# A change to a kernel

A Trainium2 kernel in raw Bass. Each change is traced through the code before it is run; then its result is given, and at the end why.

## The inputs

From the reference program:

~~~python
D_MODEL = 1024
BATCH = 1
SEQ = 2048
DEPTH = 2
GRID_W = 64
CTX_LEN = 256
D_MIX = 1024
FOUR_GROUPS = 4
FOUR_DIM = 64
D_FOUR = FOUR_GROUPS * FOUR_DIM
NA_HEADS = 6
NA_HEAD_DIM = 64
D_NA = NA_HEADS * NA_HEAD_DIM
NA_KH = 8
NA_KW = 16
GLA_HEADS = 4
GLA_DK = 48
GLA_DV = 96
D_GLA_K = GLA_HEADS * GLA_DK
D_GLA_V = GLA_HEADS * GLA_DV
GLA_RANK = 16
GLA_TAU = 16.0
GLA_CHUNK = 64
ROPE_BASE = 10000.0
EPS = 1e-6
IN_SIZES = (D_FOUR, D_FOUR, D_NA, D_NA, D_NA, D_NA, D_GLA_K, D_GLA_K, D_GLA_V, D_GLA_V, GLA_RANK, GLA_RANK)
D_IN = sum(IN_SIZES)
IN_SPLITS = tuple(int(s) for s in np.cumsum(IN_SIZES)[:-1])
_first_inputs = first_inputs
_narrow_inputs = first_inputs
DEPTH_2 = 1
N_HEADS = 8
HEAD_DIM = 64
ATTN_WIDTH = N_HEADS * HEAD_DIM
DILATIONS = ((128, 1), (512, 4), (2048, 16))
BLK = 128
ROPE_THETA = 10000.0
GMLP_GROUPS = 4
GMLP_WIDTH = D_MODEL // 2
GMLP_GROUP_DIM = GMLP_WIDTH // GMLP_GROUPS
CHUNK = 128
IN_COLS = 4 * ATTN_WIDTH + 3 * GMLP_WIDTH
def setup_inputs(seed=0):
    out = dict(first_inputs(seed))
    for name, value in second_inputs(seed + 1).items():
        if name != "x":
            out[name + "_2"] = value
    return out
def setup_inputs(seed=0):
    import zlib
    import numpy as np
    out = dict(_drawn_inputs(seed))
    spreads = {}
    factors = {'ctx': 3.016,
     'q_norm_2': 8.0,
     'k_norm_2': 8.0,
     'ln_v_g_2': 5.587,
     'ln_v_b_2': 6.109,
     'b_spatial_2': 2.918,
     'g_ple_2': 2.861,
     'b_ple_gate_2': 2.991}
    for name, (base, spread) in spreads.items():
        noise = np.random.default_rng([zlib.crc32(name.encode()), seed]).standard_normal(out[name].shape)
        drawn = base * np.exp(spread * noise) if base else spread * noise
        out[name] = __import__('jax').numpy.asarray(drawn.astype(out[name].dtype))
    for name, factor in factors.items():
        out[name] = (out[name] * factor).astype(out[name].dtype)
    return out
~~~

## The kernel

This version passes the check below. Parts that the changes do not touch are left out, as marked.

~~~python
import math
import numpy as np
import concourse.bass as bass
from concourse import mybir
from contextlib import contextmanager
F32 = mybir.dt.float32
F32R = mybir.dt.float32r
I32 = mybir.dt.int32
ALU = mybir.AluOpType
ACT = mybir.ActivationFunctionType
AX = mybir.AxisListType
D = 1024
# ... lines 13 to 15 left out
NT = LT // 128
NX = LX // 128
# ... lines 18 to 23 left out
KH, KW = 8, 16
GH, GDK, GDV, RANK, CH = 4, 48, 96, 16, 64
NCH = LT // CH
# ... lines 27 to 38 left out
    def sb(self, name, shape, dt=F32):
        return self.nc.alloc_sbuf_tensor(f"{self.name}_{name}", list(shape), dt)
# ... lines 41 to 61 left out
    def __init__(self, P, nc, area, src, eps, stored=None):
# ... lines 63 to 88 left out
def ada_phase(nc, io, keep, tokens):
    with phase(nc, "ada") as P:
# ... lines 91 to 101 left out
        with nc.Block() as block:
# ... lines 103 to 133 left out
            def _(dve):
# ... lines 135 to 142 left out
                nc.vector.tensor_scalar(arow[:, D:2 * D], arow[:, D:2 * D], 1.0, None, ALU.add).then_inc(rows_ok, 1)
# ... lines 144 to 155 left out
class Rotation:
# ... lines 157 to 164 left out
        self.bank = bank
        self.at = {n: r for r, n in enumerate(n for n, (c, a, b) in enumerate(blocks) if c in self.chunks and a < LX)}
# ... lines 167 to 175 left out
    def turn(self, pe, n, z):
# ... lines 177 to 181 left out
        self.nc.tensor.matmul(self.bank[r % 2][:, :], self.perm[:, :], z[:, :], start=True, stop=True).then_inc(self.rot_mm, 1)
    def dve(self, dve, n, a, z):
# ... lines 184 to 193 left out
        nc.vector.tensor_tensor(z[:, :], z[:, :], t[:, :], ALU.add).then_inc(self.rot_ok, 1)
class Modulation:
# ... lines 196 to 279 left out
    def row(self, dve, j):
# ... lines 281 to 284 left out
        self.nc.vector.tensor_tensor(self.grow[:, :], self.rows[0:2, :], self.brow[:, :], ALU.add).then_inc(self.row_ok, 1)
# ... lines 286 to 306 left out
class TokenTurn:
# ... lines 308 to 362 left out
    def act(self, act, h):
        for kk in (1, 3):
# ... lines 365 to 370 left out
            act.activation(self.hT.hi[:, 2 * kk:2 * kk + 2, self.cols(h)], self.tm[1 + kk // 2], ACT.Copy).then_inc(self.hi_act, 1)
# ... lines 372 to 383 left out
def norm_project_cm(P, nc, tokens, hT, ident, scale_of, shift_of, normed, ahead, w, dst, ends, area, rotation, mod=None):
# ... lines 385 to 405 left out
    with nc.Block() as block:
        @block.sync
        def _(sp):
# ... lines 409 to 423 left out
            def store(n):
                c, a, b = blocks[n]
                if n in rotation.at:
                    sp.wait_ge(rotation.rot_ok, rotation.at[n] + 1)
# ... lines 428 to 430 left out
            for n, (c, a, b) in enumerate(blocks):
# ... lines 432 to 437 left out
                elif n == first[c] and c + 1 == NC:
                    sp.wait_ge(rotation.rot_ok, len(rotation.at))
# ... lines 440 to 515 left out
        def _(dve):
# ... lines 517 to 523 left out
            def evac(h):
                for kk in (0, 2):
# ... lines 526 to 528 left out
                    for j in range(2):
                        k = 2 * kk + j
                        nc.vector.tensor_scalar(tm[0][:, j, :], tp[0][:, 256 * j:256 * (j + 1)], scale_of(k, h // 2), shift_of(k, h // 2), ALU.mult, ALU.add)
                    dve.drain().then_inc(tp_dve, 1)
                    k2 = slice(2 * kk, 2 * kk + 2)
# ... lines 534 to 548 left out
            for n, (c, a, b) in enumerate(blocks):
# ... lines 550 to 562 left out
                if n - 1 in rotation.at:
# ... lines 564 to 569 left out
        def _(act):
            def evac(h):
                for kk in (1, 3):
# ... lines 573 to 579 left out
                    act.activation(hT.hi[:, 2 * kk:2 * kk + 2, cols(h)], tm[1 + kk // 2], ACT.Copy).then_inc(hi_act, 1)
# ... lines 581 to 584 left out
            for n, (c, a, b) in enumerate(blocks):
                if n + 2 < NH:
                    evac(n + 2)
                if n % 2:
# ... lines 589 to 591 left out
                    act.activation(zo[n % 4][:, 0:b - a], acc[n % 4][:, 0:b - a], ACT.Copy).then_inc(ev_act, 1)
# ... lines 593 to 599 left out
class DecaySums:
    def __init__(self, P, nc, l, io, tiles):
# ... lines 602 to 604 left out
        self.bank = [P.ps(f"dbank{j}") for j in range(4)]
        (self.c_in, self.z_in, self.g_mm, self.g_ev, self.ln_ok, self.b_ok, self.b_out) = [P.sem(n) for n in (
            "dc_in", "dz_in", "dg_mm", "dg_ev", "dln_ok", "db_ok", "db_out")]
        self.at = {sum(tiles[:c]) + 3 * j + 1: 5 * c + j for c in range(4) for j in range(5)}
# ... lines 609 to 620 left out
        for hh in range(2):
# ... lines 622 to 625 left out
        hh, d, a, w = self.place(u)
# ... lines 627 to 630 left out
    def pe(self, pe, u):
# ... lines 632 to 639 left out
        for j in range(4):
            last = self.nc.tensor.matmul(self.bank[j][:, 0:w], self.wa[32 * j:32 * j + RANK, :], self.z[32 * j:32 * j + RANK, 0:w], start=True, stop=True)
        last.then_inc(self.g_mm, 1)
    def act(self, act, u):
        hh, d, a, w = self.place(u)
# ... lines 645 to 648 left out
        act.activation(g, self.bank[u % 4][:, 0:w], ACT.Identity, bias=self.ba[:, 2 * d + hh:2 * d + hh + 1]).then_inc(self.g_ev, 1)
# ... lines 650 to 655 left out
    def dve(self, dve, u):
        hh, d, a, w = self.place(u)
# ... lines 658 to 661 left out
        if d == 0:
            nc.vector.tensor_tensor_scan(g, self.start[:, 0:w], s, 0.0, ALU.mult, ALU.add).then_inc(self.b_ok, 1)
        else:
            nc.vector.tensor_tensor_scan(g[:, ::-1], self.start[:, 0:w], s[:, ::-1], 0.0, ALU.mult, ALU.add).then_inc(self.b_ok, 1)
    def finished(self, sp):
        sp.wait_ge(self.b_out, 16 * 20)
def project_tm(P, nc, hT, first, w, dst, widths, funcs, tiles, heads=None, spatial=None, decays=None, turn=None):
    n_chunks, width = len(funcs), max(widths)
    at = [sum(tiles[:c]) for c in range(n_chunks + 1)]
# ... lines 671 to 677 left out
    units = {n: u for u, n in enumerate(at[c] + t for c in range(n_chunks) if funcs[c] is None for t in range(tiles[c]))}
    mm_ok, ev = [P.sem(s) for s in ("tmm_ok", "tev")]
    with nc.Block() as block:
        @block.sync
        def _(sp):
# ... lines 683 to 693 left out
            for c in range(n_chunks):
# ... lines 695 to 699 left out
                for t in range(tiles[c]):
                    n = at[c] + t
                    if turn and c == 0 and t % 2 == 0 and t // 2 + 2 < turn.NH:
                        turn.load(sp, t // 2 + 2)
                    if decays and n - 2 in decays.at:
                        decays.store(sp, decays.at[n - 2])
# ... lines 706 to 712 left out
            total = at[n_chunks]
# ... lines 714 to 718 left out
        def _(pe):
# ... lines 720 to 722 left out
            for c in range(n_chunks):
                for t in range(tiles[c]):
                    n = at[c] + t
                    if decays and n in decays.at:
                        decays.pe(pe, decays.at[n])
                    if n >= 3:
                        pe.wait_ge(ev, n - 2)
                    for k in range(KC):
# ... lines 731 to 737 left out
                        if t == tiles[c] - 1:
                            last.then_inc(k_used, 1)
                    pe.drain().then_inc(mm_ok, 1) if t == tiles[c] - 1 else last.then_inc(mm_ok, 1)
        @block.vector
        def _(dve):
            def split(c):
                dve.wait_ge(w_in, 16 * (c + 1))
                for k in range(KC):
                    if c >= 1:
                        dve.wait_ge(k_used, KC * (c - 1) + k + 1)
                    s = slice(0, widths[c])
# ... lines 749 to 755 left out
            for c in range(n_chunks):
# ... lines 757 to 759 left out
                for t in range(tiles[c]):
                    if turn and c == 0 and t % 2 == 0 and t // 2 + 1 < turn.NH:
                        turn.dve(dve, t // 2 + 1)
                    if t == tiles[c] - 1 and c + 1 < n_chunks:
                        split(c + 1)
                    n = at[c] + t
                    if decays and n in decays.at:
                        decays.dve(dve, decays.at[n])
# ... lines 768 to 772 left out
        def _(pool):
            def split(c):
                for k in range(1, KC, 2):
                    pool.wait_ge(hi_ok, KC * c + k + 1)
                    s = slice(0, widths[c])
# ... lines 778 to 781 left out
            for c in range(n_chunks):
                for t in range(tiles[c]):
                    if turn and c == 0 and t % 2 == 0 and t // 2 + 1 < turn.NH:
                        turn.pool(pool, t // 2 + 1)
                    if t == tiles[c] - 1 and c + 1 < n_chunks:
                        split(c + 1)
                    n = at[c] + t
# ... lines 789 to 791 left out
        def _(act):
            if turn:
                turn.act(act, 0)
            for c in range(n_chunks):
                for t in range(tiles[c]):
                    n = at[c] + t
# ... lines 798 to 808 left out
                    if decays and n in decays.at:
                        decays.act(act, decays.at[n])
                    if spatial and c == n_chunks - 1:
                        spatial.act(act, t)
class Neighbourhood:
    def __init__(self, P, last):
        self.last = last
# ... lines 816 to 848 left out
    def bias(self, nc, dve):
# ... lines 850 to 853 left out
        nc.vector.tensor_tensor(t2[:, :, :, :].rearrange("p h r c -> p (h r) c"), t2[:, :, :, :].rearrange("p h r c -> p (h r) c"),
                                self.cmask[:, None, :].to_broadcast([128, NA_H * 15, GRID]), ALU.add)
# ... lines 856 to 861 left out
def fourier_phase(nc, l, io, keep, na):
    with phase(nc, f"four{l}") as P:
# ... lines 864 to 874 left out
        fx_in, w_in, d1_in, d2_in, w2_mm, w2_ok, ab_mm, ab_dve, ab_act, y_mm, y_ev, o_mm, o_ev = [P.sem(s) for s in (
            "fx_in", "w_in", "d1_in", "d2_in", "w2_mm", "w2_ok", "ab_mm", "ab_dve", "ab_act", "y_mm", "y_ev",
            "o_mm", "o_ev")]
# ... lines 878 to 883 left out
        NO = 16 if na.last else 16 + 2
        with nc.Block() as block:
# ... lines 886 to 921 left out
            def _(pe):
# ... lines 923 to 950 left out
                for n in range(NO):
# ... lines 952 to 964 left out
                    last.then_inc(o_mm, 1)
            @block.vector
            def _(dve):
# ... lines 968 to 974 left out
                for n in range(NO):
                    dve.wait_ge(o_mm, n + 1)
# ... lines 977 to 980 left out
            def _(act):
                for t in range(1, NAB, 2):
                    act.wait_ge(ab_mm, t + 1)
                    act.activation(ab[:, t, :], acc[3][:, :], ACT.Copy).then_inc(ab_act, 1)
                for t in range(N2):
# ... lines 986 to 988 left out
                    act.activation(yo[t % 4][:, :], acc[4 + t % 2][:, :], ACT.Copy).then_inc(y_ev, 1)
def neighbourhood_phase(nc, l, io, keep, na, pre):
    with phase(nc, f"na{l}") as P:
# ... lines 992 to 1001 left out
        ops, otp = P.ps("ops"), P.ps("otp")
# ... lines 1003 to 1005 left out
        tiles = []
        for i in range(ROWS // 2):
            w0 = min(max(2 * i - 4, 0), ROWS - KH)
            inner = 2 <= i < ROWS // 2 - 2
            tiles.append((128 * i, w0, 9 if inner else 8, w0 - 2 * i + 7, inner))
        for i in range(0 if na.last else LC // 128):
            tiles.append((LX + 128 * i, 0, 0, 0, False))
        units = [(i, h) for i in range(len(tiles)) for h in range(NA_H)]
# ... lines 1014 to 1017 left out
        def key_tiles(i):
            _, w0, nr, _, _ = tiles[i]
# ... lines 1020 to 1025 left out
        with nc.Block() as block:
            @block.sync
            def _(sp):
                sp.dma_start(v[:, :, :], io["ztm"][:, 1024:1024 + D_NA].rearrange("(t p) c -> p t c", p=128)).then_inc(v_in, 16)
                for i, t in enumerate(tiles):
# ... lines 1031 to 1034 left out
                for j in range(2):
                    sp.wait_ge(o_out[j], 16 * (len(tiles) // 2))
            @block.tensor
            def _(pe):
                def score_pair(p):
                    i, c = units[2 * p][0], units[2 * p][1] // 2
                    tok, w0, nr, _, _ = tiles[i]
# ... lines 1042 to 1066 left out
                def values(p):
# ... lines 1068 to 1073 left out
                    for m, (bk, j, _, _, vt) in enumerate(ks):
                        for h in range(2):
                            last = nc.tensor.matmul(otp[64 * h:64 * h + 64, 0:128],
                                                    v[:, vt, (2 * c + h) * 64:(2 * c + h + 1) * 64], pt[p % 2][:, h, 4 * bk + j, :],
                                                    start=(m == 0), stop=(m == len(ks) - 1), skip_group_check=True)
                    last.then_inc(pv_mm, 1)
                def back(p):
# ... lines 1081 to 1084 left out
                    nc.tensor.transpose(ops[:, c * 128:(c + 1) * 128], ot[p % 2][:, :], keep["ident"][:, :]).then_inc(back_mm, 1)
# ... lines 1086 to 1102 left out
            def _(dve):
                def softmax_max(n):
                    i, h = units[n]
                    _, _, nr, b0, inner = tiles[i]
# ... lines 1107 to 1111 left out
                    if inner:
                        nc.vector.tensor_tensor_reduce(out=ss[:, 0:wl + 256], in0=ps[:, 0:wl + 256], in1=ti[:, h, :], scale=-1.0,
                                                       scalar=HIGHEST, op0=ALU.add, op1=ALU.min, accum_out=m[:, 1:2]).then_inc(m_ok, 1)
                        return
                    if nr:
                        bias = t2[:, h, b0:b0 + nr, :].rearrange("p r c -> p (r c)")
                        nc.vector.tensor_tensor_reduce(out=ss[:, 0:wl], in0=ps[:, 0:wl], in1=bias, scale=-1.0, scalar=HIGHEST,
                                                       op0=ALU.add, op1=ALU.min, accum_out=m[:, 0:1])
# ... lines 1120 to 1122 left out
                def probs_out(n):
# ... lines 1124 to 1127 left out
                    if tiles[i][2]:
# ... lines 1129 to 1131 left out
                def out(i):
# ... lines 1133 to 1138 left out
                    nc.vector.tensor_tensor(o[i % 2][:, :].rearrange("p (h d) -> p h d", d=64),
                                            ops[:, 0:D_NA].rearrange("p (h d) -> p h d", d=64),
# ... lines 1141 to 1157 left out
            def _(act):
                def exps(n):
                    i, h = units[n]
                    w = tiles[i][2] * GRID + 256
# ... lines 1162 to 1167 left out
                def values_out(p):
# ... lines 1169 to 1171 left out
                    act.activation(ot[p % 2][:, :], otp[:, 0:128], ACT.Copy).then_inc(ot_ev, 1)
                exps(0)
                for n in range(NU):
# ... lines 1175 to 1184 left out
                    last = act.activation(pt[n // 2 % 2][:, n % 2, 4:6, :], tpb[:, 0:256].rearrange("p (a b) -> p a b", b=128), ACT.Copy)
                    if ks[-1][2] == 64:
                        last = act.activation(pt[n // 2 % 2][0:64, n % 2, 6, :], tpb[0:64, 256:384], ACT.Copy)
                    last.then_inc(tb_ev, 1)
                values_out(NP - 1)
def gla_phase(nc, l, io, keep, wo, pre):
    last_layer = l == DEPTH - 1
    NO = NX if last_layer else NT
    LQ = LX if last_layer else LT
    fwd = list(range(LX // CH, NCH)) + list(range(LX // CH))
    order = [fwd, list(range(NCH - 1, LX // CH - 1, -1)) + list(range(LX // CH - 1, -1, -1))]
    KG = (NT + 3) // 4
    with phase(nc, f"gla{l}") as P:
        mask = P.sb("mask", [128, 2, CH], I32)
        ls = pre.ls
        q, k = P.sb("q", [128, LT]), P.sb("k", [128, LT])
        v = P.sb("v", [128, NT, GH * GDV])
        qd = [pre.rows[0:2], [P.sb(f"qd1{d}", [128, LT]) for d in range(2)]]
        kd = [pre.rows[2:4], [P.sb(f"kd1{d}", [128, LT]) for d in range(2)]]
        kt = wo.kt
        ke = [kd[1], wo.ke]
        eb = pre.eb
        S = P.sb("S", [128, 2, NCH, GDV])
        at = P.sb("at", [128, 2, 2, CH])
        asum = [P.sb(f"asum{j}", [128, 2, 128]) for j in range(2)]
# ... lines 1210 to 1216 stand in the diff
        batches = [range(s0, min(s0 + UB, NCH - 1)) for s0 in range(0, NCH - 1, UB)]
        NB = len(batches)
        NS = NCH - 1
        tiles = linear_tiles(l)
        def steps_needed(n):
            return max(order[0].index(2 * n + 1), order[1].index(2 * n))
        names = ("cst_in",
                 "exp_q", "exp_k", "qd_ok", "kte_ok", "kt_mm", "kt_ev", "u_mm", "s_ok", "a_mm", "a_ok", "o_mm", "o_ok")
        m = {n: P.sem(n) for n in names}
        b_in = [P.sem(f"b{d}_in") for d in range(2)]
        q_in, k_in, v_in = P.sem("q_in"), P.sem("k_in"), P.sem("v_in")
        o_out = [P.sem(f"o_out{j}") for j in range(2)]
        def group(g):
            return range(4 * g, min(4 * g + 4, NT))
        with nc.Block() as block:
            @block.sync
            def _(sp):
                sp.dma_start(v[:, :, :], io["ztm"][:, 1024 + D_NA:TM].rearrange("(t p) c -> p t c", p=128)).then_inc(v_in, 16)
                for cc in range(2):
                    sp.dma_start(mask[64 * cc:64 * cc + 64, :, :],
                                 io["gla_mask"][64 * cc:64 * cc + 64, :, 64 * cc:64 * cc + 64]).then_inc(m["cst_in"], 16)
                sp.dma_start(qd[1][0][:, :], decay_sums(io, 1, 0)).then_inc(b_in[0], 16)
                sp.dma_start(k[:, :], io["zcm"][11, :, :]).then_inc(k_in, 16)
                sp.dma_start(qd[1][1][:, :], decay_sums(io, 1, 1)).then_inc(b_in[1], 16)
                sp.dma_start(q[:, 0:LQ], io["zcm"][9, :, 0:LQ]).then_inc(q_in, 16)
                wo.load_norm(sp, l, io)
                for g in range(2 * NO):
                    hh, n = g // NO, tiles[g % NO]
                    if g == NO:
                        sp.wait_ge(m["o_ok"], NO)
# ... lines 1247 to 1250 left out
                    sp.wait_ge(m["o_ok"], g + 1)
# ... lines 1252 to 1256 left out
            def _(pe):
                def keys_back(hh, d):
                    pe.wait_ge(m["kte_ok"], 2 * hh + d + 1)
                    for g in range(KG):
                        j = KG * d + g
                        if j >= (2 if hh else 4):
                            pe.wait_ge(m["kt_ev"], 2 * KG * hh + j - (1 if hh else 3))
                        elif hh:
                            pe.wait_ge(m["s_ok"], NS)
# ... lines 1266 to 1268 left out
                        last.then_inc(m["kt_mm"], 1)
                def states(hh, i):
                    if i == 0:
                        pe.wait_ge(m["kt_ev"], KG * 2 * (hh + 1))
                        pe.wait_ge(v_in, 16)
                    if hh and i == 1:
                        pe.wait_ge(m["a_ok"], NO)
                    if hh and i == 3:
                        pe.wait_ge(m["o_ok"], NO)
                    if i == 4:
                        pe.wait_ge(m["s_ok"], NS * hh + batches[0][-1] + 1)
                    elif i > 4:
                        pe.wait_ge(m["s_ok"], NS * hh + batches[i - 1][-1] + 1)
                    for s in batches[i]:
                        for d in range(2):
                            c = order[d][s]
                            p0 = 64 * (c % 2)
                            for h in range(2):
                                last = nc.tensor.matmul(ups[i][c % 2][64 * h:64 * h + 64, (s - batches[i][0]) * GDV:(s - batches[i][0] + 1) * GDV],
                                                        kt[d][p0:p0 + 64, c // 2, 64 * h:64 * h + 64],
                                                        v[p0:p0 + 64, c // 2, (2 * hh + h) * GDV:(2 * hh + h + 1) * GDV], start=True, stop=True)
                    last.then_inc(m["u_mm"], 1)
                def products(g):
                    hh, n = g // NO, tiles[g % NO]
                    if g % NO < 2:
                        pe.wait_ge(m["s_ok"], NS * hh + batches[1 + g % NO][-1] + 1)
                    if g >= 2:
                        pe.wait_ge(m["a_ok"], g - 1)
                    for d in range(2):
                        for x in range(2):
                            for h in range(2):
                                cc = h ^ x
                                c = 2 * n + cc
                                last = nc.tensor.matmul(aps[g % 2][h][64 * cc:64 * cc + 64, d * CH:(d + 1) * CH],
                                                        kd[hh][d][64 * h:64 * h + 64, c * CH:(c + 1) * CH],
                                                        qd[hh][d][64 * h:64 * h + 64, c * CH:(c + 1) * CH], start=True, stop=True)
                    last.then_inc(m["a_mm"], 1)
                def outputs(g):
# ... lines 1307 to 1316 stand in the diff
                        for x in range(2):
# ... lines 1318 to 1324 stand in the diff
                    last.then_inc(m["o_mm"], 1)
                keys_back(0, 0)
                keys_back(0, 1)
                for hh in range(2):
                    for i in range(5):
                        states(hh, i)
                    if hh:
                        pe.wait_ge(m["qd_ok"], 2)
                    products(hh * NO)
                    for n in range(NO):
                        if n + 1 < NO:
                            products(hh * NO + n + 1)
                        if hh == 0 and n == 6:
                            keys_back(1, 0)
                        elif hh == 0 and n == 8:
                            keys_back(1, 1)
                        outputs(hh * NO + n)
                        if n < 2:
                            states(hh, 5 + n)
            @block.vector
            def _(dve):
                def keys_decayed(d):
                    dve.wait_ge(m["exp_k"], d + 1)
                    dve.wait_ge(k_in, 16)
                    nc.vector.tensor_tensor(kd[1][d][:, :], k[:, :], kd[1][d][:, :], ALU.mult)
                    dve.drain()
                def keys_to_end(hh, d):
                    nc.vector.tensor_tensor(ke[hh][d][:, :].rearrange("p (c t) -> p c t", t=CH),
                                            kd[hh][d][:, :].rearrange("p (c t) -> p c t", t=CH),
                                            eb[:, hh, d, :, None].to_broadcast([128, NCH, CH]), ALU.mult).then_inc(m["kte_ok"], 1)
                def queries_decayed(d):
                    dve.wait_ge(m["exp_q"], d + 1)
                    dve.wait_ge(q_in, 16)
                    nc.vector.tensor_tensor(qd[1][d][:, 0:LQ], q[:, 0:LQ], qd[1][d][:, 0:LQ], ALU.mult).then_inc(m["qd_ok"], 1)
                def prepare(n):
                    if n in (0, 2):
                        keys_decayed(n // 2)
                    elif n in (1, 3):
                        keys_to_end(1, n // 2)
                    elif n in (4, 5):
                        queries_decayed(n - 4)
                def chain(hh, i):
                    dve.wait_ge(m["u_mm"], hh * NB + i + 1)
                    for s in batches[i]:
                        for d in range(2):
                            c, nx = order[d][s], order[d][s + 1]
                            nc.vector.scalar_tensor_tensor(S[:, d, nx, :], S[:, d, c, :], eb[:, hh, d, c:c + 1],
                                                           ups[i][c % 2][:, (s - batches[i][0]) * GDV:(s - batches[i][0] + 1) * GDV],
                                                           ALU.mult, ALU.add)
                        dve.drain().then_inc(m["s_ok"], 1)
                def masked(g):
                    dve.wait_ge(m["a_mm"], g + 1)
                    if g >= 2:
                        dve.wait_ge(m["o_mm"], g - 1)
                    for h in range(2):
                        nc.vector.copy_predicated(at[:, h, :, :].rearrange("p a b -> p (a b)"),
                                                  mask[:, :, :].rearrange("p b c -> p (b c)"), aps[g % 2][h][:, 0:2 * CH])
                    dve.drain()
                    for cc in range(2):
                        r = slice(64 * cc, 64 * cc + 64)
                        last = nc.vector.tensor_tensor(asum[g % 2][r, :, r], at[r, :, 0, :], at[r, :, 1, :], ALU.add)
                    last.then_inc(m["a_ok"], 1)
                    dve.drain()
                for d in range(2):
                    keys_to_end(0, d)
                nc.vector.memset(at[:, :, :, :], 0.0)
                for j in range(2):
                    nc.vector.memset(asum[j][:, :, :], 0.0)
                for d in range(2):
                    nc.vector.memset(S[:, d, order[d][0], :], 0.0)
                dve.drain()
                dve.wait_ge(m["cst_in"], 32)
                for hh in range(2):
                    for i in range(4):
                        chain(hh, i)
                    for n in range(NO):
                        masked(hh * NO + n)
                        if n < 3:
                            chain(hh, 4 + n)
                        elif hh == 0:
                            prepare(n - 3)
                        if hh and n >= 2:
                            wo.low(nc, dve, n - 2)
                for j in range(NO - 2, 2 * KC):
                    wo.low(nc, dve, j)
            @block.scalar
            def _(act):
                def exp_keys(hh, d):
                    act.wait_ge(b_in[d], 16)
                    bc = qd[hh][d][:, :].rearrange("p (c t) -> p c t", t=CH)
                    act.activation(eb[:, hh, d, :], bc[:, :, CH - 1] if d == 0 else bc[:, :, 0], ACT.Exp, scale=1.0 / 16)
                    act.wait_ge(m["kt_mm"], KG * (d + 1))
                    act.activation(kd[hh][d][:, :], qd[hh][d][:, :], ACT.Exp, scale=-1.0 / 16).then_inc(m["exp_k"], 1)
                def exp_queries(hh, d):
                    act.drain()
                    act.activation(qd[hh][d][:, 0:LQ], qd[hh][d][:, 0:LQ], ACT.Exp, scale=1.0 / 16, bias=ls[:, 0:1]).then_inc(m["exp_q"], 1)
                def keys_out(hh, d):
                    for g in range(KG):
                        j = KG * d + g
                        act.wait_ge(m["kt_mm"], 2 * KG * hh + j + 1)
                        n = len(group(g))
                        act.activation(kt[d][:, 4 * g:4 * g + n, :],
                                       back_bank(hh, j)[:, 0:128 * n].rearrange("p (a b) -> p a b", b=128), ACT.Copy).then_inc(m["kt_ev"], 1)
                def values_out(g):
                    act.wait_ge(m["o_mm"], g + 1)
# ... lines 1430 to 1436 stand in the diff
                for d in range(2):
                    exp_keys(1, d)
                    exp_queries(1, d)
                for n in range(NO):
                    if n == 6:
                        keys_out(1, 0)
                    elif n == 8:
                        keys_out(1, 1)
                    values_out(n)
                for n in range(NO):
                    values_out(NO + n)
                    if n == KC // 2:
                        act.wait_ge(m["u_mm"], 2 * NB)
                    if n < KC:
                        wo.high(act, n)
class LinearInputs:
# ... lines 1453 to 1472 left out
    def act(self, act, j):
        what, d, a = self.pieces[j]
        b, e = self.rows[d], self.rows[2 + d]
        if what == "ends":
            act.wait_ge(self.sums_in[d], 16)
            act.wait_ge(self.ls_ok, 1)
            bc = b[:, :].rearrange("p (c t) -> p c t", t=CH)
            act.activation(self.eb[:, 0, d, :], bc[:, :, CH - 1] if d == 0 else bc[:, :, 0], ACT.Exp, scale=1.0 / 16)
# ... lines 1481 to 1496 left out
def linear_tiles(l):
    tiles = [n for j in range(NX // 2) for n in (NX // 2 - 1 - j, NX // 2 + j)]
    return tiles if l == DEPTH - 1 else list(range(NX, NT)) + tiles
# ... lines 1500 to 1502 left out
class OutputWeights:
    def __init__(self, P, nc, l, pre):
# ... lines 1505 to 1513 left out
        self.gw, self.mx, self.gt = P.sb("gw", [128, GH, GDV]), P.sb("mx0", [128, D]), P.sb("gt0", [128, D])
# ... lines 1515 to 1522 left out
    def load_norm(self, sp, l, io):
        for h in range(GH):
            sp.dma_start(self.gw[:, h, :], io["gla_norm_w"][l:l + 1, :].to_broadcast([128, GDV])).then_inc(self.gw_in, 16)
# ... lines 1526 to 1529 left out
    def high(self, act, k):
        act.wait_ge(self.raw_in[k], 16)
        act.activation(self.hi[:, k, :], self.raw[k], ACT.Copy).then_inc(self.hi_ok, 1)
    def low(self, nc, dve, j):
        k, c = j // 2, slice(512 * (j % 2), 512 * (j % 2 + 1))
# ... lines 1535 to 1544 left out
        self.last = nc.alloc_semaphore(f"tok{l}_last")
# ... lines 1546 to 1554 left out
def out_phase(nc, l, io, keep, wo, stored):
    NO = NX if l == DEPTH - 1 else NT
# ... lines 1557 to 1562 left out
    with phase(nc, f"out{l}") as P:
# ... lines 1564 to 1570 left out
        sq = P.sb("sq", [128, GH, GDV])
# ... lines 1572 to 1587 left out
        with nc.Block() as block:
            @block.sync
            def _(sp):
                for t in range(NO):
                    rows = slice(seq[t] * 128, (seq[t] + 1) * 128)
# ... lines 1593 to 1621 left out
            def _(dve):
                def mixed(t):
                    j = t % 2
                    g = mx[j][:, 640:1024].rearrange("p (h d) -> p h d", d=GDV)
# ... lines 1626 to 1628 left out
                    nc.vector.tensor_reduce(ss[:, j, 0, :], sq[:, :, :], AX.X, ALU.add).then_inc(ss_ok, 1)
# ... lines 1630 to 1633 left out
                    nc.vector.tensor_tensor(sq[:, :, :], gt[j][:, 640:1024].rearrange("p (h d) -> p h d", d=GDV), gw[:, :, :], ALU.mult)
# ... lines 1635 to 1637 left out
                    nc.vector.tensor_tensor(g, g, ss[:, j, 1, :, None].to_broadcast([128, GH, GDV]), ALU.mult)
# ... lines 1639 to 1655 left out
                def residual(t):
# ... lines 1657 to 1665 left out
                    nc.vector.tensor_tensor(x[t % NXB][:, :], x[t % NXB][:, :], y[:, :], ALU.add).then_inc(res_ok if last_layer else x_ok, 1)
# ... lines 1667 to 1698 left out
            def _(act):
                def root(t):
                    act.wait_ge(ss_ok, t + 1)
                    act.activation(ss[:, t % 2, 1, :], ss[:, t % 2, 0, :], ACT.Sqrt, scale=1.0 / GDV, bias=keep["eps"][:, 0:1]).then_inc(sr_ok, 1)
# ... lines 1703 to 1721 left out
                for t in range(NO):
# ... lines 1723 to 1725 left out
                    act.activation(mT[t % 2].hi[:, 4:8, :], tp[t % 2][1][:, :].rearrange("p (a b) -> p a b", b=128), ACT.Copy).then_inc(t_act, 1)
# ... lines 1727 to 1768 left out
class HeadNormRope:
# ... lines 1770 to 1793 left out
    def tables_dve(self, dve):
# ... lines 1795 to 1809 left out
        for w, (turn, add) in enumerate(((0.25, math.pi / 2), (0.0, 0.0))):
            if w:
                dve.wait_ge(self.sc_ok, 1)
            nc.vector.tensor_scalar(trn[:, :, :], ang[:, :, :], 1 / TWO_PI, turn, ALU.mult, ALU.add)
            dve.drain()
            nc.vector.tensor_scalar(trn[:, :, :], trn[:, :, :], MAGIC, None, ALU.add)
# ... lines 1816 to 1819 left out
            nc.vector.scalar_tensor_tensor(whole, trn[:, :, :], -C1, ang[:, :, :], ALU.mult, ALU.add)
            dve.drain()
            nc.vector.scalar_tensor_tensor(whole, trn[:, :, :], -C2, whole, ALU.mult, ALU.add)
            dve.drain()
            nc.vector.scalar_tensor_tensor(whole, trn[:, :, :], -C3, whole, ALU.mult, ALU.add)
            dve.drain()
            nc.vector.tensor_scalar(whole, whole, add, LIM, ALU.add, ALU.min)
# ... lines 1827 to 1830 left out
    def act(self, act, u, bank):
# ... lines 1832 to 1834 left out
        act.activation(self.sq[j][:, :, :].rearrange("p h d -> p (h d)"), bank[:, :], ACT.Square).then_inc(self.sq_ok, 1)
# ... lines 1836 to 1838 left out
    def dve(self, dve, u, bank, out, bank_read, stored, stores):
# ... lines 1840 to 1845 left out
        nc.vector.tensor_tensor(x[:, :, :], bank[:, :].rearrange("p (h d) -> p h d", d=HD),
                                self.wqk[:, w, None, :].to_broadcast([128, HB, HD]), ALU.mult).then_inc(bank_read, 1)
        nc.vector.tensor_reduce(self.ss[:, j, 0, :], self.sq[j][:, :, :], AX.X, ALU.add).then_inc(self.ss_ok, 1)
# ... lines 1849 to 1861 left out
    def pool(self, pool, u, out, stored, stores):
# ... lines 1863 to 1871 left out
        nc.gpsimd.tensor_tensor(y[:, :, 32:64], self.pp[:, 0, :, :], self.pp[:, 1, :, :], ALU.add).then_inc(self.y_pool, 1)
# ... lines 1873 to 1876 left out
class SpatialNorm:
# ... lines 1878 to 1890 left out
    def dve(self, dve, t, v, ev, n):
# ... lines 1892 to 1906 left out
        vec.tensor_tensor(v[:, :], v[:, :], self.b[:, :], ALU.add).then_inc(self.v_ok, 1)
# ... lines 1908 to 1939 left out
def branch_phase(nc, io, keep, fw):
# ... lines 1941 to 1945 left out
    NB = len(blocks)
    NS = 2 * NB
    NU = 2 * NX
    AHEAD = 3
    with phase(nc, "br") as P:
# ... lines 1951 to 1961 left out
        S = [[P.ps(f"S{h}{j}") for j in range(2)] for h in range(2)]
# ... lines 1963 to 1987 left out
        with nc.Block() as block:
# ... lines 1989 to 2017 left out
            def _(pe):
# ... lines 2019 to 2052 left out
                def values(s):
# ... lines 2054 to 2061 left out
                    for a in range(2):
                        c = 128 * (2 * (s % 2) + a)
                        for w in hs:
                            for h in range(2):
                                last = nc.tensor.matmul(OT[64 * h:64 * h + 64, 128 * a:128 * a + 128],
                                                        vp[(n - 1 + w) % 5][:, c + 64 * h:c + 64 * h + 64], pt[s % 2][:, a, 2 * h + w, :],
                                                        start=(w == hs[0]), stop=(w == 1), skip_group_check=True)
# ... lines 2069 to 2080 left out
                for s in range(NS + 2):
                    if s + 1 < NS:
# ... lines 2083 to 2087 left out
                    if s < NS:
                        transposes(s, 0)
                    if 1 <= s <= NS:
# ... lines 2091 to 2093 left out
                    if s < NS:
# ... lines 2095 to 2100 left out
            def _(dve):
                def maxima(s):
# ... lines 2103 to 2107 left out
                    for a in range(2):
                        if s >= 2:
                            dve.wait_ge(t_mm[a], s - 1)
                        for h in range(2):
                            c = 512 + 4 * (s % 2) + 2 * a + h
                            last = nc.vector.tensor_tensor_reduce(out=s_sb[s % 2][:, a, h, c0:256], in0=S[h][s % 2][:, 256 * a + c0:256 * a + 256],
                                                                  in1=band[:, blocks[n][0], c0:256], scale=-1.0, scalar=HIGHEST, op0=ALU.add, op1=ALU.min,
# ... lines 2115 to 2137 left out
            def _(act):
                def taken(u):
# ... lines 2140 to 2145 left out
                    act.activation(dst, src, ACT.Copy).then_inc(x_ev, 1)
# ... lines 2147 to 2156 left out
                def values_out(s):
# ... lines 2158 to 2160 left out
                    act.activation(ot[s % 2][:, :, :], OT[:, 0:256].rearrange("p (a b) -> p a b", b=128), ACT.Copy).then_inc(ot_ev, 1)
# ... lines 2162 to 2164 left out
                for s in range(NS + 2):
# ... lines 2166 to 2171 left out
                    if s >= 3 and s % 2:
                        n = (s - 3) // 2
                        act.wait_ge(back_mm, s - 1)
                        act.activation(o[n % 3][:, 0:512], O[:, :], ACT.Copy).then_inc(o_ev, 1)
def mixed_phase(nc, io, keep, fw):
    with phase(nc, "mo") as P:
# ... lines 2178 to 2189 left out
        (wsT_mm, wsT_ok, ed_ok, ex_ok, sg_mm, sg_ev, mx_ok, t_mm, hi_act, t_ev, o_mm, h_ok, sq_ok) = [P.sem(n) for n in (
# ... lines 2191 to 2196 left out
        with nc.Block() as block:
# ... lines 2198 to 2226 left out
            def _(pe):
# ... lines 2228 to 2243 left out
                def project(t):
# ... lines 2245 to 2250 left out
                    last.then_inc(o_mm, 1)
# ... lines 2252 to 2266 left out
            def _(dve):
# ... lines 2268 to 2305 left out
                def take(t):
                    dve.wait_ge(t_mm, t + 1)
                    if t >= 2:
                        dve.wait_ge(o_mm, t - 1)
# ... lines 2310 to 2316 left out
                def residual(t):
                    dve.wait_ge(o_mm, t + 1)
# ... lines 2319 to 2338 left out
            def _(act):
# ... lines 2340 to 2342 left out
                def take(t):
                    act.wait_ge(t_mm, t + 1)
                    if t >= 2:
                        act.wait_ge(o_mm, t - 1)
                    act.activation(mT[t % 2].hi[:, 4:8, :], TE[:, :].rearrange("p (a b) -> p a b", b=128), ACT.Copy).then_inc(hi_act, 1)
# ... lines 2348 to 2363 left out
def last_phase(nc, io, keep, fw):
    with phase(nc, "fin") as P:
# ... lines 2366 to 2387 left out
        with nc.Block() as block:
# ... lines 2389 to 2450 left out
            def _(dve):
# ... lines 2452 to 2480 left out
                def finish(t):
# ... lines 2482 to 2487 left out
                    vec.tensor_tensor(h[t % 4][:, :], h[t % 4][:, :], sg[t % 2][:, :], ALU.add).then_inc(out_ok, 1)
# ... lines 2489 to 2508 left out
            def _(act):
# ... lines 2510 to 2521 left out
                def halves(ks):
                    for k in ks:
                        act.wait_ge(fw.rows_in[k], 16)
                        act.activation(hi(k), fw.rows[:, k, :], ACT.Copy).then_inc(w_hi, 1)
# ... lines 2526 to 2553 left out
def first_layer(nc, l, io, keep, before, stored):
    last = l == DEPTH - 1
    xin = (lambda g: io["x"] if g < 4 else io["ctx"]) if l == 0 else (lambda g: io["z2"][0:LX, D:2 * D] if g < 4 else io["z2"][0:LC, 2 * D:3 * D])
    with phase(nc, f"tw{l}") as W:
# ... lines 2558 to 2562 left out
        with nc.cleanup_on_exit():
# ... lines 2564 to 2573 left out
            with phase(nc, f"tm{l}") as P:
                tiles = [NX if last else NT] * 2 + [NT] * 2
# ... lines 2576 to 2613 left out
        before, stored = stored, TokenStores(nc, l, 7 if l == DEPTH - 1 else 5)
        first_layer(nc, l, io, keep, before, stored)
    second_block(nc, io, keep, stored)
def laid_out(a):
    f = lambda n: np.ascontiguousarray(a[n])
    sizes = (256, 256, 384, 384, 384, 384, 192, 192, 384, 384, 16, 16)
    at = np.cumsum((0,) + sizes)
# ... lines 2621 to 2659 left out
def shape_tables():
# ... lines 2661 to 2699 left out
    inside = (cq[None, :] >= st[:, None]) & (cq[None, :] < st[:, None] + KW)
# ... lines 2701 to 2723 left out
~~~

## The check

Each version is built for the chip and then run in the instruction-level simulator with its race detector on. The run must end, and the outputs must be finite and agree with the reference within bounds. A version can fail by a data race, a semaphore race, a deadlock, NaN or inf, wrong values, a read of memory that it has not written, or a refusal by the build. The simulator fills memory that was never written with NaN and refuses most reads of bytes that still belong to an earlier tile.

## Change 1, to the kernel above

~~~diff
--- before.py
+++ after.py
@@ -1210,7 +1210,7 @@
         o = [P.sb(f"o{j}", [128, 2 * GDV]) for j in range(2)]
         bank = [P.ps(f"bank{n}") for n in range(8)]
         aps = [[bank[2 * j + h] for h in range(2)] for j in range(2)]
-        ops = [bank[4], bank[5]]
+        ops = [[bank[4 + h][:, 256 * j:256 * j + GDV] for h in range(2)] for j in range(2)]
         ups = [[bank[b] for b in pair] for pair in ((6, 7), (0, 1), (2, 3), (4, 5), (6, 7), (6, 7), (6, 7))]
         back_bank = lambda hh, j: bank[6 + j % 2 if hh else 4 + j % 4]
         UB = 5
@@ -1307,10 +1307,10 @@
                     hh, n = g // NO, tiles[g % NO]
                     pe.wait_ge(m["a_ok"], g + 1)
                     pe.wait_ge(m["s_ok"], NS * hh + max(steps_needed(n), batches[3][-1] + 1))
-                    if g >= 1:
-                        pe.wait_ge(m["o_ok"], g)
+                    if g >= 2:
+                        pe.wait_ge(m["o_ok"], g - 1)
                     for h in range(2):
-                        nc.tensor.matmul(ops[h][:, 0:GDV], asum[g % 2][:, h, :],
+                        nc.tensor.matmul(ops[g % 2][h], asum[g % 2][:, h, :],
                                          v[:, n, (2 * hh + h) * GDV:(2 * hh + h + 1) * GDV],
                                          start=True, stop=False, skip_group_check=True)
                     for d in range(2):
@@ -1318,7 +1318,7 @@
                             for h in range(2):
                                 cc = h ^ x
                                 c = 2 * n + cc
-                                last = nc.tensor.matmul(ops[h][64 * cc:64 * cc + 64, 0:GDV],
+                                last = nc.tensor.matmul(ops[g % 2][h][64 * cc:64 * cc + 64, :],
                                                         qd[hh][d][64 * h:64 * h + 64, c * 64:(c + 1) * 64],
                                                         S[64 * h:64 * h + 64, d, c, :], start=False, stop=(d == 1),
                                                         skip_group_check=True)
@@ -1430,7 +1430,7 @@
                     if g >= 2:
                         act.wait_ge(o_out[g % 2], 16 * (g // 2))
                     for h in range(2):
-                        last = act.activation(o[g % 2][:, h * GDV:(h + 1) * GDV], ops[h][:, 0:GDV], ACT.Copy)
+                        last = act.activation(o[g % 2][:, h * GDV:(h + 1) * GDV], ops[g % 2][h], ACT.Copy)
                     last.then_inc(m["o_ok"], 1)
                 keys_out(0, 0)
                 keys_out(0, 1)
~~~

### Trace

1. The hunks in order.
 - `ops` changes from two whole banks (4, 5) to `ops[j][h] = bank[4 + h][:, 256*j:256*j+96]`: group parity j picks the column half, and head h picks the bank.
 - `outputs(g)`: the wait on `o_ok` goes from `>= g` (g>=1) to `>= g-1` (g>=2). The first matmul writes `ops[g % 2][h]`.
 - The accumulating matmuls write `ops[g % 2][h][64*cc:64*cc+64, :]`.
 - `values_out` on ACT reads `ops[g % 2][h]`.

2. Bounds and legality. A bank holds 512 fp32 per partition. Half 0 covers columns 0..95 and half 1 covers 256..351, byte offset 1024, inside 2 KiB. `bank[..][:, a:b]` is an AP, and slicing it again with `[64*cc:64*cc+64, :]` gives a 64x96 AP. Passing `ops[g % 2][h]` directly hands over an AP [128, 96]. The o tile slice is also [128, 96]. Shapes agree.

3. Other users of banks 4 and 5. `ups[3]` is (4, 5), used by `states(hh, 3)`, and `back_bank(0, j)` is bank 4 + j%4. For hh=1, `states(1, 3)` waits `o_ok >= NO`, which covers all values_out of hh 0, both halves. In `outputs`, `s_ok >= NS*hh + batches[3][-1] + 1` holds the first write until the chain has read `ups[3]`. With UB=5, that slot spans columns 0..479, overlapping both halves, and this one wait covers both. `keys_back(1, ·)` uses banks 6 and 7. These closures do not depend on the old depth.

4. Who else leaned on the removed `o_ok >= g`? asum and at reuse goes through `o_mm`: `masked(g)` waits `o_mm >= g-1`. S of hh=1 is written by `chain(1, 0)` after hh=0's outputs. PE issues states(1,0) after outputs(NO-1) in queue order, and matmuls complete in program order per the Trainium skill's TensorE page, so `u_mm` implies those reads are done. The store's `o[g % 2]` is guarded by `o_out` on ACT. Sync waits `o_ok >= g+1`, which is unchanged.

5. Same-bank access by two engines. Question: can PE write bank 4 while ACT reads it? Trip g=0: PE writes bank 4/5 columns 0..95, o_mm=1. ACT `values_out(0)` waits o_mm>=1 and reads bank 4 columns 0..95 on all partitions, then bank 5. Trip g=1: the guard `g >= 2` is false, so PE has no `o_ok` wait. It waits `a_ok >= 2` and `s_ok >= NS*hh + max(steps_needed(n), ...)`. Neither counter is raised by ACT. So PE starts `matmul(ops[1][0], ...)` on bank 4 columns 256..351, partitions 0..127, while ACT may be reading columns 0..95 of that bank on the same four quadrants.

6. Does anything order them indirectly? At g=1, `a_ok` comes from DVE `masked(1)`, which waits `a_mm >= 2`, not on ACT. Middle trip g=6: PE waits `o_ok >= 5`, meaning values_out(0..4) are done. values_out(5) reads half 1 after o_mm=6, and outputs(6) writes half 0. Before it come `products(7)`, `keys_back(1, 0)` and `a_ok >= 7`. `keys_back` has `kt_ev` waits, and ACT issues `keys_out(1, 0)` before `values_out(6)`, after values_out(5), so trip 6 may be ordered partly by that. Trips without keys_back, such as 2 to 5, have no such link. The last trip of the phase, g = 2*NO-1, waits `o_ok >= 2*NO-2`, leaving the read of the group before it open.

7. Is it harmful? The Trainium skill's PSUM page says a collision goes by bank × quadrant, not by address: a TensorE write against a ScalarE read at disjoint columns raises the error, and the rule is to semaphore-guard by bank. The race check counts a bank conflict. Here byte ranges are disjoint but the bank and quadrants are the same.

8. Accumulation bits. The `start=True` matmul at g=1 clears the whole bank's has_written bits on four quadrants, half 0 included. Group g=0 is closed by then: PE issues all of outputs(0) first, in order. The clear leaves data, and ACT's read of half 0 gets its values. At g=2, half 0 is started again. No open sum is lost, since bank 4 has only h=0 and bank 5 only h=1. This closes.

9. Deadlock. Waits only became weaker, and ACT still increments `o_ok` once per group. No cycle is added.

10. Weighing: values, bits, bounds and reuse of banks 4/5 hold. What stands is the unordered pair of step 5: from g=1 on, PE writes bank 4 or 5 in one half while ACT reads the other half of the same bank and quadrants. The forecast is a PSUM bank conflict reported as a data race, first met around outputs(1) against values_out(0).

Verdict before the run: it fails with a data race (chance of passing: 6 in 100).

### Result

The version failed with a data race.

~~~text
PsumBankConflict: PSUM bank conflict (core 0): PE WRITE(gla0_bank4) and the earlier Activation READ(gla0_bank4) both use PSUM bank 4, partitions 0-31, and nothing orders them: the earlier instruction is Activation instruction #686 and engine PE is only synchronized with Activation instructions through #679.
Prior Instruction I-12670 : ACT Activation wait:S[gla0_o_mm]>=1 out=[dt.float32@gla0_o0_set:[[192, 128], [1, 96]]] in=[dt.float32@gla0_bank4_set:[[512, 128], [1, 96]], 0, 1, 0] func=ActivationFunctionType.Copy 
Current Instruction I-11098 :  PE Matmult wait:S[gla0_s_ok]>=20 out=[dt.float32@gla0_bank4_set+256:[[512, 128], [1, 96]]] in=[dt.float32@gla0_v_set+6528:[[6912, 128], [1, 96]], dt.float32@gla0_asum1_set:[[256, 128], [1, 128]]] start_tensor_calc=True stop_tensor_calc=False tile_size=(128, 128) tile_position=(0, 0) 
~~~

## Trying a fix

Step 5 found it. `outputs(1)`, the Matmult at `gla0_bank4_set+256` using `asum1`, meets `values_out(0)`, Activation #686, which waits for `o_mm` 1; PE is synchronized only through #679. Parity must pick the bank, heads the half, with one `start` and row tiles kept apart.

~~~diff
--- before.py
+++ after.py
@@ -1211,5 +1211,5 @@
         bank = [P.ps(f"bank{n}") for n in range(8)]
         aps = [[bank[2 * j + h] for h in range(2)] for j in range(2)]
-        ops = [[bank[4 + h][:, 256 * j:256 * j + GDV] for h in range(2)] for j in range(2)]
+        ops = [[bank[4 + j][:, 256 * h:256 * h + GDV] for h in range(2)] for j in range(2)]
         ups = [[bank[b] for b in pair] for pair in ((6, 7), (0, 1), (2, 3), (4, 5), (6, 7), (6, 7), (6, 7))]
         back_bank = lambda hh, j: bank[6 + j % 2 if hh else 4 + j % 4]
@@ -1222,5 +1222,5 @@
             return max(order[0].index(2 * n + 1), order[1].index(2 * n))
         names = ("cst_in",
-                 "exp_q", "exp_k", "qd_ok", "kte_ok", "kt_mm", "kt_ev", "u_mm", "s_ok", "a_mm", "a_ok", "o_mm", "o_ok")
+                 "exp_q", "exp_k", "qd_ok", "kte_ok", "kt_mm", "kt_ev", "u_mm", "s_ok", "a_mm", "a_ok", "o_half", "o_mm", "o_ok")
         m = {n: P.sem(n) for n in names}
         b_in = [P.sem(f"b{d}_in") for d in range(2)]
@@ -1313,8 +1313,8 @@
                         nc.tensor.matmul(ops[g % 2][h], asum[g % 2][:, h, :],
                                          v[:, n, (2 * hh + h) * GDV:(2 * hh + h + 1) * GDV],
-                                         start=True, stop=False, skip_group_check=True)
-                    for d in range(2):
-                        for x in range(2):
-                            for h in range(2):
+                                         start=(h == 0), stop=False, skip_group_check=True)
+                    for h in range(2):
+                        for d in range(2):
+                            for x in range(2):
                                 cc = h ^ x
                                 c = 2 * n + cc
@@ -1323,4 +1323,7 @@
                                                         S[64 * h:64 * h + 64, d, c, :], start=False, stop=(d == 1),
                                                         skip_group_check=True)
+                        if h == 0:
+                            last.then_inc(m["o_half"], 1)
+                            pe.wait_ge(m["o_half"], g + 1)
                     last.then_inc(m["o_mm"], 1)
                 keys_back(0, 0)
~~~

Group g uses bank 4 + g % 2, and `o_ok >= g - 1` covers that bank's previous reader, so PE and ACT meet only in different banks. Head 0's `start` clears the bank's bits; head 1 then overwrites its own columns and both accumulate. The `o_half` wait separates the two row tiles, now in one bank. Left risks are one more semaphore and how the simulator treats a group opened without `start`; both look small. Chance of passing: 83 in 100.

The patched version passed the check.

The pass confirms that parity by bank removes the conflict and that one `start` per group gives the right values. This cures the fault and keeps two groups in flight. It gives up the overlap of the two heads' row tiles: PE waits on `o_half` in each group, which matters because both now write the same bank and quadrants. No run tested that wait alone, and the patched version was not run on a chip.

## Why change 1 failed

The deciding rule comes from the message, and the Trainium skill's PSUM page agrees: two engines on one bank and quadrant need an order, even at disjoint columns. Before the change, `pe.wait_ge(m["o_ok"], g)` for g >= 1 supplied it.

A chip would be harmed whenever the two accesses overlap: the page reports `PSUM_COLLISION` and mostly wrong data for a colliding read. That was not run here.

The trace in hindsight. The forecast was right. Step 5 decided it.

Step 10 is too wide in "from g=1 on". Trip NO is ordered, because `states(1, 3)` waits `o_ok` >= NO first. Trip 6 is ordered too: with KG=5, `keys_back(1, 0)` at j=2 waits `kt_ev` >= 11, which needs `keys_out(1, 0)`, issued after `values_out(5)`. Trip 8 is ordered likewise: j=7 waits `kt_ev` >= 16, past the 15 reached before `keys_out(1, 1)`.

Step 4 is wrong about `at`: only DVE writes and reads it, so DVE's own order and its `dve.drain()` calls guard its reuse. The `o_mm` wait guards `asum`.

Step 6 left trip 6 at "may be ordered partly"; that wait settles it. The failing run stops at the first conflict, so it leaves the later trips and step 8's layout, with each head's halves in one bank, untested. The patched version runs all trips, but with the two heads in one bank and a single `start`.

To carry over. When a change splits a PSUM bank's columns between buffers and relaxes a wait between their users, check that any two engines' accesses to one bank and quadrant are still ordered, whichever columns they touch and whether they read or write.
